# A change to a kernel

A Trainium2 kernel in raw Bass for eight cores. Each change is traced through the code before it is run; then its result is given, and at the end why.

## The inputs

From the reference program:

~~~python
D_MODEL = 1024
BATCH = 4
SEQ = 4096
DEPTH = 1
GRID_W = 64
NA_HEADS = 8
NA_HEAD_DIM = 64
NA_WIDTH = NA_HEADS * NA_HEAD_DIM
NA_WIN_ROWS = 8
NA_WIN_COLS = 16
F_GROUPS = 4
F_GROUP_DIM = 128
F_WIDTH = F_GROUPS * F_GROUP_DIM
MEM_TOKENS = 256
MEM_HEADS = 4
MEM_HEAD_DIM = 128
MEM_WIDTH = MEM_HEADS * MEM_HEAD_DIM
N_BRANCHES = 3
D_FF = 4 * D_MODEL
IN_WIDTH = 3 * NA_WIDTH + F_WIDTH + MEM_WIDTH + N_BRANCHES * D_MODEL
EPS = 1e-6
NEG_INF = -1e30
def setup_inputs(seed: int = 0) -> dict:
    key = jax.random.key(seed)
    ks = jax.random.split(key, 20)
    f32 = jnp.float32
    def w(k, shape, fan_in):
        return jax.random.normal(k, shape, f32) * (fan_in ** -0.5)
    def gain(k, n):
        return 1.0 + 0.02 * jax.random.normal(k, (n,), f32)
    return {
        "x": jax.random.normal(ks[0], (BATCH, SEQ, D_MODEL), f32),
        "mem": jax.random.normal(ks[1], (BATCH, MEM_TOKENS, D_MODEL), f32),
        "norm1_g": gain(ks[2], D_MODEL),
        "w_in": w(ks[3], (D_MODEL, IN_WIDTH), D_MODEL),
        "b_gate": 0.01 * jax.random.normal(ks[4], (N_BRANCHES * D_MODEL,), f32),
        "na_q_g": gain(ks[5], NA_HEAD_DIM),
        "na_k_g": gain(ks[6], NA_HEAD_DIM),
        "na_rpb": 0.1 * jax.random.normal(ks[7], (NA_HEADS, 2 * NA_WIN_ROWS - 1, 2 * NA_WIN_COLS - 1), f32),
        "w_na_o": w(ks[8], (NA_WIDTH, D_MODEL), NA_WIDTH),
        "w_f": w(ks[9], (F_WIDTH, D_MODEL), F_WIDTH),
        "mem_norm_g": gain(ks[10], D_MODEL),
        "w_mem_kv": w(ks[11], (D_MODEL, 2 * MEM_WIDTH), D_MODEL),
        "mem_q_g": gain(ks[12], MEM_HEAD_DIM),
        "mem_k_g": gain(ks[13], MEM_HEAD_DIM),
        "w_mem_o": w(ks[14], (MEM_WIDTH, D_MODEL), MEM_WIDTH),
        "w_out": w(ks[15], (D_MODEL, D_MODEL), D_MODEL),
        "norm2_g": gain(ks[16], D_MODEL),
        "w_ff1": w(ks[17], (D_MODEL, D_FF), D_MODEL),
        "w_ff2": w(ks[18], (D_FF, D_MODEL), D_FF),
    }
~~~

## The kernel

This version passes the check below. Parts that the changes do not touch are left out, as marked.

~~~python
from contextlib import ExitStack
import numpy as np
import ml_dtypes
import concourse.bass as bass
import concourse.mybir as mybir
from concourse.bass_utils import run_bass_kernel_spmd
F32 = mybir.dt.float32
BF16 = mybir.dt.bfloat16
AF = mybir.ActivationFunctionType
ALU = mybir.AluOpType
EPS = 1e-6
NEG = -1e30
D = 1024
SEQ = 4096
NOWN = 2048
NFR = 18
NA_NCH = 13
def na_band(tl):
    if tl < 2:
        return 0, 4, 4 * tl
    return tl - 2, 5, 8
V_G1, V_G2, V_GM, V_BG, V_QG, V_KG, V_MQG, V_MKG = 0, 8, 16, 24, 48, 49, 50, 51
NVEC = 64
NBLK = 17
MEM_BLK = 5
def _mixed(*lists):
    return [it for its in zip(*lists) for it in its]
def _tb(kind, tb):
    return [(kind, tb, hp) for hp in range(4)]
def _vt(t0, n=4):
    return [("v", t, 0) for t in range(t0, t0 + n)]
ITEMS = (_vt(0) + _tb("k", 0) + _tb("q", 0) + _mixed(_vt(4), _tb("k", 1), _tb("q", 1))
         + [("mk", 0, 0), ("mv", 0, 0), ("mk", 0, 2), ("mv", 1, 0)] + _mixed(_vt(8), _tb("k", 2), _tb("q", 2))
         + _mixed(_tb("q", 3)[:3], _tb("k", 3)[:3], _vt(12, 3)) + [("q", 3, 3), ("k", 3, 3), ("k", 4, 0), ("v", 15, 0), ("k", 4, 2)]
         + _vt(16, 2))
NORMED = [i for i, it in enumerate(ITEMS) if it[0] in ("k", "q", "mk")]
UNIT = {i: u for u, i in enumerate(NORMED)}
NU1 = len(NORMED)
LAST_MEM = ITEMS.index(("mv", 1, 0))
LAST_Q = ITEMS.index(("q", 3, 3))
SLOTS = [("f", i) for i in range(30)] + [("q", 0), ("f", 30), ("q", 1), ("f", 31)]
SUMS_AFTER = {0: 1, 5: 2, 9: 3, 13: 4, 17: 5, 21: 6, 24: 7, 26: 8, 28: 9, 31: 10, 34: 11, 37: 12, 40: 13, 43: 14, 46: 15, 49: 16}
SQ_AFTER = {3: 2, 7: 3, 10: 4, **{i: n + 1 for i, n in SUMS_AFTER.items() if 4 <= n < NBLK - 1}}
CAST_AFTER = {1: 1, 6: 2}
WU_AFTER, QZ_AFTER = (34, 41), 53
def h_block(n):
    return n if n < MEM_BLK else n - 1
def is_pair(it):
    return it[0] == "mk" or (it[0] == "k" and it[1] == 4)
BIAS_AT = len(ITEMS) - 4
def blocks_needed(it):
    kind, a, b = it
    if kind in ("mk", "mv"):
        return MEM_BLK + 1
    last = a // 2 if kind == "v" else min(2 * a + 1, 8)
    return (last if last < MEM_BLK else last + 1) + 1
SB = [0]
for _n in range(64):
    SB.append(SB[-1] + (na_band(_n % 16)[1] + 1) // 2)
SCORE_BANKS, OUT_BANKS = (0, 1, 2, 7), (3, 4)
H0, H1 = slice(0, 64), slice(64, 128)
HT_OFF = 0
R1_OFF = 32768
KT_OFF, VA_OFF, QT_OFF = R1_OFF, R1_OFF + 9216, R1_OFF + 18576
KM_OFF, VM_OFF = R1_OFF + 26768, R1_OFF + 27792
W0 = R1_OFF + 28816
ARENA = W0 + 43008
def build():
    nc = bass.Bass("TRN2", target_bir_lowering=False)
    def dram(n, s, d, kind="ExternalInput"):
        return nc.dram_tensor(n, s, d, kind=kind).ap()
# ... lines 72 to 82 left out
    vecs_d = dram("vecs", [128, NVEC], F32)
    nab_d = dram("nabias", [4, 128, 2 * NA_NCH, 128], F32)
    tab_d = dram("ftab", [128, 32, 128], BF16)
    cst_d = dram("consts", [128, 4, 128], BF16)
# ... lines 87 to 89 left out
    def wview(w):
        return w.rearrange("(k p) c -> p k c", p=128)
    st = ExitStack()
    with st:
        def sb(n, s, d):
            return st.enter_context(nc.sbuf_tensor(n, s, d))
        def sem(n):
            return st.enter_context(nc.semaphore(n))
        ar = sb("arena", [128, ARENA], BF16)
        def reg(off, n):
            return ar[:, off:off + n]
        def regf(off, n):
            return ar[:, off:off + 2 * n].bitcast(F32)
        cst = sb("cst", [128, 4, 128], BF16)
# ... lines 104 to 107 left out
        ps = [st.enter_context(nc.psum_tensor("ps%d" % i, [128, 512], F32)) for i in range(8)]
        psb = [p[:].bitcast(BF16) for p in ps]
        ident, blk64, ones, row_dft = cst[:, 0, :], cst[:, 1, :], cst[:, 2, :], cst[:, 3, :]
        HT = reg(HT_OFF, 32768).rearrange("p (k t) -> p k t", k=8)
        KT = reg(KT_OFF, 9216).rearrange("p (h t) -> p h t", h=4)
        Va = reg(VA_OFF, NFR * 520).rearrange("p (f h e) -> p f h e", f=NFR, h=8)
        QT = reg(QT_OFF, 8192).rearrange("p (h t) -> p h t", h=4)
        kmT = reg(KM_OFF, 1024).rearrange("p (h t) -> p h t", h=4)
        vm = reg(VM_OFF, 1024).rearrange("p (c d) -> p c d", c=2)
        xb = [regf(W0 + 4096 * i, 2048) for i in range(3)]
        sq = [reg(W0 + 12288 + 2048 * i, 2048) for i in range(2)]
        hm = reg(W0 + 16384, 2048).rearrange("p (k t) -> p k t", k=8)
        rs = [regf(W0 + 18432 + 512 * i, 256) for i in range(2)]
        hsq = [reg(W0 + 19456 + 512 * i, 512) for i in range(2)]
        tf = [regf(W0 + 20480 + 1024 * i, 512) for i in range(2)]
        wkv = reg(W0 + 22528, 8192).rearrange("p (k c) -> p k c", k=8)
        wqkv = [reg(W0 + 30720 + 4096 * i, 4096).rearrange("p (k c) -> p k c", k=8) for i in range(3)]
        oT = reg(W0, 8192).rearrange("p (k t) -> p k t", k=4)
        PTr = [reg(W0 + 8192 + 1280 * i, 1280) for i in range(2)]
        PTm = [reg(W0 + 10752 + 1280 * i, 1280) for i in range(3)]
        Ur = [reg(W0 + 14592 + 512 * i, 512) for i in range(2)]
        Xr = [reg(W0 + 20480 + 512 * i, 512) for i in range(4)]
        wu = reg(W0 + 22528, 4096).rearrange("p (k c) -> p k c", k=8)
        wuf = regf(W0 + 26624, 2048).rearrange("p (k c) -> p k c", k=4)
        nab = [reg(o, 3328).rearrange("p (c q) -> p c q", c=26) for o in (W0 + 26624, W0 + 15616)]
        qzf = [reg(W0 + 30720 + 4096 * i, 4096) for i in range(2)]
        qzz = [q.rearrange("p (t h q) -> p t h q", t=16, h=2) for q in qzf]
        upper = HT[:, :, 2048:4096]
        XT = upper.rearrange("p k (j e) -> p k j e", j=4)
        ftab = reg(W0 + 38912, 4096).rearrange("p (j n) -> p j n", j=32)
        wmq = reg(QT_OFF, 4096).rearrange("p (k c) -> p k c", k=8)
        mtq = [regf(QT_OFF + 4096 + 1024 * i, 512) for i in range(3)]
        omT = reg(W0 + 8192, 8192).rearrange("p (k t) -> p k t", k=4)
        mqb = [reg(W0 + 18944 + 512 * i, 512) for i in range(2)]
        pt = [reg(W0 + 25600 + 512 * i, 512) for i in range(4)]
        msq = [reg(W0 + 27648 + 512 * i, 512) for i in range(2)]
        mtf = [regf(W0 + 28672 + 1024 * i, 512) for i in range(4)]
        Z = reg(W0 + 16384, 8192).rearrange("p (m t) -> p m t", m=4)
        wg = [reg(R1_OFF + 4096 * i, 4096) for i in range(2)]
        gws = [b[:, 0:3072].rearrange("p (b k c) -> p b k c", b=3, k=8) for b in wg]
        wos = [b[:, 3072:4096].rearrange("p (b k c) -> p b k c", b=2, k=4) for b in wg]
        Wf2 = reg(R1_OFF + 8192, 4096).rearrange("p (m c) -> p m c", m=4)
        wf = reg(R1_OFF + 12288, 4096).rearrange("p (g c) -> p g c", g=4)
        cwf = reg(R1_OFF + 16384, 11 * 128).rearrange("p (n c) -> p n c", n=11)
        wout = reg(R1_OFF + 12288, 8192).rearrange("p (k c) -> p k c", k=8)
        tmpf = [regf(R1_OFF + 20480 + 1024 * i, 512) for i in range(6)]
        mT = upper
        x1 = [regf(W0 + 8192 * ((tb + 3) % 4), 4096).rearrange("p (k t) -> p k t", k=8) for tb in range(4)]
        nsq = [reg(R1_OFF + 8192 + 512 * i, 512) for i in range(4)]
        nrs = [regf(R1_OFF + 10240 + 1024 * i, 512) for i in range(2)]
        h2T = HT[:, :, 0:2048]
        ffw = [W0 + 32768, R1_OFF]
        w1s = [reg(o, 4096).rearrange("p (k c) -> p k c", k=8) for o in ffw]
        w2s = [reg(o + 4096, 4096).rearrange("p (k c) -> p k c", k=4) for o in ffw]
        aTs = [upper[:, 4 * i:4 * i + 4, :] for i in range(2)]
        WORDER = ((2, 0), (1, 1), (0, 0))
        wst = [regf(o, 4096).rearrange("p (k c) -> p k c", k=8) for o in (W0 + 22528, QT_OFF)]
        def h_rows(k, r0, n):
            return HT[:, k, r0 * 64:(r0 + n) * 64]
        d_cst = sem("d_cst")
        d_x = [sem("d_x%d" % i) for i in range(3)]
        d_xa = sem("d_xa")
        d_wa, d_wb = [sem("d_wa%d" % i) for i in range(3)], [sem("d_wb%d" % i) for i in range(3)]
        v_cw, a_cw = sem("v_cw"), sem("a_cw")
        d_wkv, d_wu = sem("d_wkv"), sem("d_wu")
        a_warm = sem("a_warm")
        v_vec2, v_one = sem("v_vec2"), sem("v_one")
        a_sq, p_ss, a_ln, a_rs, v_h = sem("a_sq"), sem("p_ss"), sem("a_ln"), sem("a_rs"), sem("v_h")
        p_it, v_it = sem("p_it"), sem("v_it")
        f_sq, f_s, f_ln, f_ex = sem("f_sq"), sem("f_s"), sem("f_ln"), sem("f_ex")
        v_wu, g_qz, v_qz = sem("v_wu"), sem("g_qz"), sem("v_qz")
        d_nab, a_nab = [sem("d_nab%d" % i) for i in range(2)], sem("a_nab")
        p_s, a_e, v_pm, p_o = sem("p_s"), sem("a_e"), sem("v_pm"), sem("p_o")
        v_r, v_on, p_ot, a_ot = sem("v_r"), sem("v_on"), sem("p_ot"), sem("a_ot")
        p_u, v_u, p_x, a_x = sem("p_u"), sem("v_u"), sem("p_x"), sem("a_x")
        d_xo = [sem("d_xo%d" % i) for i in range(4)]
        d_xt, d_tab, p_z, az, vz = sem("d_xt"), sem("d_tab"), sem("p_z"), sem("a_z"), sem("v_z")
        d_wmq, p_mq, v_mq = sem("d_wmq"), sem("p_mq"), sem("v_mq")
        m_cp, m_sq, m_s, m_ln, m_ex = sem("m_cp"), sem("m_sq"), sem("m_s"), sem("m_ln"), sem("m_ex")
        p_ms, a_me, p_mo, p_md = sem("p_ms"), sem("a_me"), sem("p_mo"), sem("p_md")
        a_ml, a_mx, v_mo = sem("a_ml"), sem("a_mx"), sem("v_mo")
        d_wf, d_cwf, p_wf, v_wf = sem("d_wf"), sem("d_cwf"), sem("p_wf"), sem("v_wf")
        d_wg, d_wout = [sem("d_wg%d" % i) for i in range(2)], sem("d_wout")
# ... lines 191 to 196 left out
        FOLD = {0: [(0, 0), (1, 1)], 1: [(2, 2), (3, 3)], 2: [(0, 4), (1, 5), (2, 6), (3, 7)], 3: [(1, 8), (2, 9), (3, 10)]}
        FOLD_FIRST, FOLD_AT = {16: (1,), 18: (5,), 19: (7,)}, {15: (0,), 16: (2,), 17: (3, 4), 18: (6,)}
        FOLD_BANK = (5, 5, 5, 6, 5, 6, 5, 6)
        ZUSE = [(0, 0, "a"), (1, 0, "v"), (2, 64, "v"), (2, 0, "v"), (3, 64, "a")]
        RING = (0, 1, 5, 6, 2, 3, 7, 4)
        def z_bank(q):
            return ps[RING[q % 8]]
        def query_bank(i):
            return ps[i - 2 if i in (2, 3) else 5]
        def score_bank(m, c):
            return ps[(2, 7)[c] if m == 0 else c]
        BR = (0, 2, 1)
        def gate_banks(idx):
            return ps[RING[(2 * idx + 4) % 8]], ps[RING[(2 * idx + 5) % 8]]
        def z_taken(e, q):
            b, i = q // 5, q % 5
            if ZUSE[i][2] == "a":
                e.wait_ge(az, 2 * b + (1 if i == 0 else 2))
            else:
                e.wait_ge(vz, 3 * b + i)
        def sync_prog(e):
            def load_wa(n):
                wi, stage = WORDER[n]
                e.dma_start(out=wst[stage][:, 0:4, :], in_=wqkv_d[wi][:, 0:4, :]).then_inc(d_wa[wi], 16)
            def load_wb(n):
                wi, stage = WORDER[n]
                e.dma_start(out=wst[stage][:, 4:8, :], in_=wqkv_d[wi][:, 4:8, :]).then_inc(d_wb[wi], 16)
            def load_block(n):
                src = memt_d if n == MEM_BLK else xt_d[h_block(n)]
                e.dma_start(out=xb[n % 3], in_=src).then_inc(d_x[n % 3], 16)
# ... lines 227 to 248 left out
            for n in range(3, NBLK):
                e.wait_ge(v_h, 8 * (n - 2))
                load_block(n)
            e.wait_ge(p_it, len(ITEMS))
            e.dma_start(out=ftab, in_=tab_d).then_inc(d_tab, 16)
            for i in range(32):
# ... lines 255 to 264 left out
            def load_x(tb):
                for h in range(2):
                    e.dma_start(out=x1[tb][:, :, h * 256:(h + 1) * 256], in_=xt_d[2 * tb + h].rearrange("p (k t) -> p k t", k=8)).then_inc(d_xr[tb], 16)
# ... lines 268 to 272 left out
            for i in range(32):
                tb, d = i // 8, i % 8
                if d % 2 == 1 and i < 30:
                    e.wait_ge(v_f2, 7 * 32 + i + 1)
                    e.dma_start(out=y[tb, :, d - 1:d + 1, :], in_=x1[tb][:, d - 1:d + 1, :]).then_inc(d_y, 16)
                elif i >= 30:
                    e.wait_ge(v_f2, 7 * 32 + i + 1)
                    e.dma_start(out=y[tb, :, d, :], in_=x1[tb][:, d, :]).then_inc(d_y, 16)
            e.wait_ge(d_y, 17 * 16)
        def gpsimd_prog(e):
            def square(i):
                if i == 0:
                    e.wait_ge(v_pm, 48)
                e.wait_ge(m_cp, i + 1)
                if i >= 2:
                    e.wait_ge(m_s, i - 1)
                e.tensor_tensor(out=msq[i % 2], in0=mtq[i % 3], in1=mtq[i % 3], op=ALU.mult).then_inc(m_sq, 1)
            e.wait_ge(v_cw, 3)
            e.wait_ge(a_cw, 3)
            e.dma_start(out=wkv, in_=wview(w_mem_kv)).then_inc(d_wkv, 16)
            e.wait_ge(p_it, LAST_MEM + 1)
            e.dma_start(out=wuf, in_=wu_d[:, 0:4, :]).then_inc(d_wu, 16)
            e.wait_ge(v_wu, 4)
            e.dma_start(out=wuf, in_=wu_d[:, 4:8, :]).then_inc(d_wu, 16)
            e.wait_ge(v_wu, 8)
            e.dma_start(out=nab[0], in_=nab_d[0]).then_inc(d_nab[0], 16)
            e.wait_ge(p_it, LAST_Q + 1)
            e.memset(qzf[0].bitcast(F32), 0.0).then_inc(g_qz, 1)
            e.wait_ge(p_it, len(ITEMS))
            e.memset(qzf[1].bitcast(F32), 0.0).then_inc(g_qz, 1)
            for hp in range(1, 4):
                if hp == 1:
                    e.wait_ge(v_it, len(ITEMS))
                    e.wait_ge(v_h, 8 * NBLK)
                else:
                    e.wait_ge(v_pm, 16 * (hp - 1))
                e.dma_start(out=nab[hp % 2], in_=nab_d[hp]).then_inc(d_nab[hp % 2], 16)
            e.wait_ge(v_qz, 8)
            e.dma_start(out=wmq, in_=wmq_d).then_inc(d_wmq, 16)
            for i in range(3):
                square(i)
            e.wait_ge(p_o, 64)
            e.dma_start(out=wf, in_=w_f.rearrange("(g p) c -> p g c", p=128)).then_inc(d_wf, 16)
            for dc in range(2):
                e.dma_start(out=wg[dc], in_=wg_d[dc]).then_inc(d_wg[dc], 16)
            for i in range(3, 16):
                square(i)
            e.wait_ge(p_z, 20)
            e.dma_start(out=w1s[0], in_=w1_d[0]).then_inc(d_w1[0], 16)
            e.dma_start(out=w2s[0], in_=w2_d[0]).then_inc(d_w2[0], 16)
# ... lines 323 to 336 left out
        def wait_bank_read(e, g):
            grp, i = g // 48, g % 48
            if i < 16:
                e.wait_ge(a_rl, 16 * grp + i + 1)
            else:
                e.wait_ge(v_f2, 32 * grp + i - 16 + 1)
        def ff_bank(g):
            return ps[RING[(g + 6) % 8]]
        def out_bank(w):
            return ps[RING[(4 + w % 6) % 8]]
        def sums_bank(tb):
            return ps[RING[2 + tb % 2]]
        def merged_mul(idx):
            return (idx // 3) * 5 + (1, 2, 4)[idx % 3]
        def tensor_prog(e):
            def token_sums(n):
# ... lines 353 to 359 left out
                for k in range(8):
                    if n == 0 and k == 4:
                        e.wait_ge(a_sq, 2)
                    ins = e.matmul(out, lhsT=ones, rhs=sq[n % 2][:, k * 256:(k + 1) * 256], start=(k == 0), stop=(k == 7))
                ins.then_inc(p_ss, 1)
            def head_sums(i):
                u = UNIT[i]
                if u >= 2:
                    e.wait_ge(f_ln, u - 1)
                e.wait_ge(f_sq, u + 1)
                mat = ones if ITEMS[i][0] == "mk" else blk64
                e.matmul(ps[5 + u % 2][:], lhsT=mat, rhs=hsq[u % 2], start=True, stop=True).then_inc(f_s, 1)
            def project(i):
                kind, a, b = it = ITEMS[i]
                out = ps[i % 5][:]
                if i >= 5:
                    e.wait_ge(v_it, i - 4)
                if i > 0:
                    e.wait_ge(v_h, 8 * blocks_needed(it))
# ... lines 379 to 385 left out
                if is_pair(it):
                    for n in (b, b + 1):
                        half = out[:, (n - b) * 256:(n - b) * 256 + 256]
                        for k in range(8):
                            if kind == "mk":
                                ins = e.matmul(half, lhsT=wkv[:, k, n * 128:(n + 1) * 128], rhs=hm[:, k, :], start=(k == 0), stop=(k == 7))
                            else:
                                ins = e.matmul(half, lhsT=wqkv[1][:, k, n * 128:(n + 1) * 128], rhs=h_rows(k, 32, 4), start=(k == 0), stop=(k == 7))
                    ins.then_inc(p_it, 1)
                    return
                for k in range(8):
# ... lines 397 to 400 left out
                    if kind == "v":
                        ins = e.matmul(out, lhsT=h_rows(k, 2 * a, 2), rhs=wqkv[2][:, k, :], start=(k == 0), stop=(k == 7))
                    elif kind == "mv":
                        ins = e.matmul(out, lhsT=hm[:, k, a * 128:(a + 1) * 128], rhs=wkv[:, k, 512:1024], start=(k == 0), stop=(k == 7))
                    else:
                        w = wqkv["qkv".index(kind)][:, k, b * 128:(b + 1) * 128]
                        ins = e.matmul(out, lhsT=w, rhs=h_rows(k, 8 * a, 8), start=(k == 0), stop=(k == 7))
                ins.then_inc(p_it, 1)
            e.wait_ge(d_cst, 32)
            token_sums(0)
            for i in range(len(ITEMS)):
                project(i)
                if i - 1 in UNIT:
# ... lines 414 to 416 left out
            def slot_in(t, half):
                kind, i = SLOTS[t]
                out = ps[5 + t % 2][:]
                if half == 0 and t >= 2:
                    was, n = SLOTS[t - 2]
                    if was == "f":
                        e.wait_ge(a_x, n + 1)
                    else:
                        e.wait_ge(m_ln, n + 1)
                if kind == "q" and half == 0:
                    e.wait_ge(d_wmq, 16)
                for k in range(4 * half, 4 * half + 4):
# ... lines 429 to 434 left out
            def slot_out(t):
                kind, i = SLOTS[t]
                out = ps[5 + t % 2][:]
                if kind == "f":
                    e.wait_ge(v_u, i + 1)
                    e.matmul(out, lhsT=row_dft, rhs=Ur[i % 2], start=True, stop=True).then_inc(p_x, 1)
                else:
                    e.wait_ge(m_sq, i + 1)
                    e.matmul(out, lhsT=ones, rhs=msq[i % 2], start=True, stop=True).then_inc(m_s, 1)
            def scores(n):
                hp, tl = n // 16, n % 16
                b0, nb, voff = na_band(tl)
                if tl == 0:
                    e.wait_ge(v_qz, 2 * hp + 2)
                for j in range(nb):
                    use = SB[n] + j // 2
                    if j % 2 == 0 and use >= 4:
                        e.wait_ge(a_e, use - 3)
                    f = b0 + j
                    ins = e.matmul(ps[SCORE_BANKS[use % 4]][:, (j % 2) * 256:(j % 2) * 256 + 256], lhsT=KT[:, hp, f * 128:(f + 1) * 128],
                                   rhs=qzz[hp % 2][:, tl].rearrange("p h q -> p (h q)"), start=True, stop=True)
                    if j % 2 == 1 or j == nb - 1:
                        ins.then_inc(p_s, 1)
            def outputs(n):
                hp, tl, par = n // 16, n % 16, n % 2
                b0, nb, voff = na_band(tl)
                e.wait_ge(v_pm, n + 1)
                if n >= 2:
                    e.wait_ge(a_ot, n - 1)
                for hh in range(2):
                    for j in range(nb):
                        ins = e.matmul(ps[OUT_BANKS[par]][:, hh * 65:(hh + 1) * 65], lhsT=PTm[n % 3][:, j * 256 + hh * 128:j * 256 + (hh + 1) * 128],
                                       rhs=Va[:, b0 + j, 2 * hp + hh, :], start=(j == 0), stop=(j == nb - 1))
                ins.then_inc(p_o, 1)
            def turn_outputs(n):
                par = n % 2
                e.wait_ge(v_on, n + 1)
                e.transpose(out=psb[OUT_BANKS[par]][:, 512:640], in_=onb[par][:], identity=ident).then_inc(p_ot, 1)
            def query_projection(i):
                h, tb = i // 4, i % 4
                if i in (2, 3):
                    e.wait_ge(a_e, 179 + i)
                elif i == 4:
                    e.wait_ge(m_ln, 2)
                else:
                    e.wait_ge(m_cp, i)
                for k in range(8):
                    ins = e.matmul(query_bank(i)[:], lhsT=wmq[:, k, h * 128:(h + 1) * 128], rhs=h_rows(k, 8 * tb, 8), start=(k == 0), stop=(k == 7))
                ins.then_inc(p_mq, 1)
            def fold_wf(q):
# ... lines 485 to 488 left out
                if q == 0:
                    e.wait_ge(m_cp, 16)
                elif q == 3:
                    e.wait_ge(m_ln, 16)
                else:
                    e.wait_ge(v_wf, q if q < 3 else q - 1)
                for n, (g, i) in enumerate(FOLD[m]):
                    ins = e.matmul(ps[FOLD_BANK[q]][:], lhsT=cwf[:, i, :], rhs=wf[:, g, half * 512:(half + 1) * 512], start=(n == 0), stop=(n == len(FOLD[m]) - 1))
                ins.then_inc(p_wf, 1)
            e.wait_ge(f_ln, NU1)
            e.wait_ge(v_h, 8 * NBLK)
            e.wait_ge(v_wu, 8)
            slot_in(0, 0)
            slot_in(0, 1)
            e.wait_ge(v_it, len(ITEMS))
            e.wait_ge(a_ln, NBLK)
            for s in range(68):
# ... lines 506 to 511 left out
                if s in (64, 65):
                    query_projection(s - 62)
                if s % 2 == 0 and s // 2 < 34 and SLOTS[s // 2][0] == "f":
                    slot_out(s // 2)
                if 3 <= s < 67:
# ... lines 517 to 519 left out
            def column_dft(q):
# ... lines 521 to 542 left out
                ins.then_inc(p_z, 1)
            e.wait_ge(a_e, SB[64])
            for i in range(2, 20):
                if 3 <= i < 15:
# ... lines 547 to 549 left out
                if 3 <= i < 17:
# ... lines 551 to 555 left out
                    e.wait_ge(m_sq, u + 1)
                    e.matmul(ps[6][:], lhsT=ones, rhs=msq[u % 2], start=True, stop=True).then_inc(m_s, 1)
                if i == 19:
                    column_dft(0)
# ... lines 560 to 574 left out
                if 2 <= i < 18:
# ... lines 576 to 581 left out
                    for c in range(2):
                        e.matmul(score_bank(m, c)[:], lhsT=kmT[:, h, c * 128:(c + 1) * 128], rhs=mqb[m % 2], start=True, stop=True).then_inc(p_ms, 1)
                for q in FOLD_AT.get(i, ()):
                    fold_wf(q)
# ... lines 586 to 616 left out
            def norm_sums(w):
                tb, d = w // 8, w % 8
                if d == 0 and tb >= 2:
                    e.wait_ge(n_ln, tb - 1)
                elif w == 0:
                    e.wait_ge(a_g, 96)
                elif w == 8:
                    e.wait_ge(v_m, 160)
                e.wait_ge(n_sq, w + 1)
                e.matmul(sums_bank(tb)[:], lhsT=ones, rhs=nsq[w % 4], start=(d == 0), stop=(d == 7)).then_inc(n_s, 1)
# ... lines 627 to 673 left out
        def scalar_prog(e):
            def token_squares(n):
                if n == 0:
                    e.wait_ge(d_xa, 16)
                    e.activation(out=sq[0][:, 0:1024], in_=xb[0][:, 0:1024], func=AF.Square).then_inc(a_sq, 1)
                    e.wait_ge(d_x[0], 16)
                    e.activation(out=sq[0][:, 1024:2048], in_=xb[0][:, 1024:2048], func=AF.Square).then_inc(a_sq, 1)
                    return
                e.wait_ge(d_x[n % 3], 16 * (n // 3 + 1))
                if n >= 2:
                    e.wait_ge(p_ss, n - 1)
                e.activation(out=sq[n % 2], in_=xb[n % 3], func=AF.Square).then_inc(a_sq, 1)
            def token_rstd(n):
                e.wait_ge(p_ss, n + 1)
                if n >= 2:
                    e.wait_ge(v_h, 8 * (n - 1))
                r = rs[n % 2]
                e.activation(out=r, in_=ps[7][:, (n % 2) * 256:(n % 2) * 256 + 256], func=AF.Ln, scale=1.0 / D, bias=EPS).then_inc(a_ln, 1)
                e.wait_ge(a_ln, n + 1)
                e.activation(out=r, in_=r, func=AF.Exp, scale=-0.5).then_inc(a_rs, 1)
            def head_squares(i):
                u = UNIT[i]
                e.wait_ge(p_it, i + 1)
                if u >= 2:
                    e.wait_ge(f_s, u - 1)
                e.activation(out=hsq[u % 2], in_=ps[i % 5][:], func=AF.Square).then_inc(f_sq, 1)
            def head_rstd(i):
                u, t = UNIT[i], tf[UNIT[i] % 2]
                inv = 1.0 / 128 if ITEMS[i][0] == "mk" else 1.0 / 64
                e.wait_ge(f_s, u + 1)
                if u >= 2:
                    e.wait_ge(v_it, NORMED[u - 2] + 1)
                e.activation(out=t, in_=ps[5 + u % 2][:], func=AF.Ln, scale=inv, bias=EPS).then_inc(f_ln, 1)
                e.wait_ge(f_ln, u + 1)
                e.activation(out=t, in_=t, func=AF.Exp, scale=-0.5).then_inc(f_ex, 1)
            def cast_w(n):
                wi, stage = WORDER[n]
                e.wait_ge(d_wb[wi], 16)
                e.activation(out=wqkv[wi][:, 4:8, :], in_=wst[stage][:, 4:8, :], func=AF.Copy).then_inc(a_cw, 1)
            def bias_exp(hp, piece):
                if piece == 0:
                    e.wait_ge(d_nab[hp % 2], 16 * (hp // 2 + 1))
                c = slice(*((0, 7), (7, 14), (14, 20), (20, 26))[piece])
                e.activation(out=nab[hp % 2][:, c, :], in_=nab[hp % 2][:, c, :], func=AF.Exp).then_inc(a_nab, 1)
            e.dma_start(out=cst[:], in_=cst_d).then_inc(d_cst, 16)
            e.dma_start(out=vec[:], in_=vecs_d).then_inc(d_cst, 16)
# ... lines 720 to 738 left out
            def query_ln(u):
                t1 = mtf[u % 2]
                if u >= 2:
                    e.wait_ge(v_mq, u - 1)
                e.wait_ge(m_s, u + 1)
                e.activation(out=t1, in_=ps[5 if u < 2 else 6][:], func=AF.Ln, scale=1.0 / 128, bias=EPS).then_inc(m_ln, 1)
            def query_rstd(u):
                t1 = mtf[u % 2]
                e.wait_ge(m_ln, u + 1)
                e.activation(out=t1, in_=t1, func=AF.Exp, scale=-0.5).then_inc(m_ex, 1)
            for s in range(68):
                if s == 62:
                    query_ln(0)
                if s >= 4:
                    n = s - 4
                    hp, tl, par = n // 16, n % 16, n % 2
                    e.wait_ge(p_ot, n + 1)
                    e.activation(out=oT[:, hp, tl * 128:(tl + 1) * 128], in_=psb[OUT_BANKS[par]][:, 512:640], func=AF.Copy).then_inc(a_ot, 1)
                if s < 64:
                    n, tl, par = s, s % 16, s % 2
# ... lines 759 to 761 left out
                    for bi in range((nb + 1) // 2):
                        use = SB[n] + bi
                        ncol = min(512, (nb - 2 * bi) * 256)
                        e.wait_ge(p_s, use + 1)
                        e.activation(out=PTr[par][:, bi * 512:bi * 512 + ncol], in_=ps[SCORE_BANKS[use % 4]][:, 0:ncol], func=AF.Exp).then_inc(a_e, 1)
                if s == 62:
                    query_rstd(0)
# ... lines 769 to 809 left out
            for idx in range(96):
# ... lines 811 to 815 left out
                e.wait_ge(p_g, idx + 1)
                e.activation(out=tmpf[3 * (setn % 2) + pos], in_=gate_banks(idx)[0][:], func=AF.Sigmoid, bias=vec[:, bcol:bcol + 1]).then_inc(a_g, 1)
            def norm_rstd(tb):
                r = nrs[tb % 2]
                if tb >= 2:
                    e.wait_ge(v_ht, 8 * (tb - 1))
                e.wait_ge(n_s, 8 * tb + 8)
                e.activation(out=r, in_=sums_bank(tb)[:], func=AF.Ln, scale=1.0 / D, bias=EPS).then_inc(n_ln, 1)
                e.wait_ge(n_ln, tb + 1)
                e.activation(out=r, in_=r, func=AF.Exp, scale=-0.5).then_inc(n_rs, 1)
# ... lines 826 to 861 left out
        def vector_prog(e):
            def token_scale(n):
                e.wait_ge(a_rs, n + 1)
                gcol = V_GM if n == MEM_BLK else V_G1
                b = h_block(n)
                for k in range(8):
                    dst = hm[:, k, :] if n == MEM_BLK else HT[:, k, 256 * b:256 * b + 256]
                    e.scalar_tensor_tensor(out=dst, in0=xb[n % 3][:, k * 256:(k + 1) * 256], scalar=vec[:, gcol + k:gcol + k + 1],
                                           in1=rs[n % 2], op0=ALU.mult, op1=ALU.mult).then_inc(v_h, 1)
            def take(i):
                kind, a, b = it = ITEMS[i]
                src = ps[i % 5][:]
                if kind == "v":
                    e.wait_ge(p_it, i + 1)
                    e.tensor_copy(out=Va[:, a, :, 0:64], in_=src.rearrange("p (h d) -> p h d", h=8)).then_inc(v_it, 1)
                    return
                if kind == "mv":
                    e.wait_ge(p_it, i + 1)
                    e.tensor_copy(out=vm[:, a, :], in_=src).then_inc(v_it, 1)
                    return
                u = UNIT[i]
                e.wait_ge(f_ex, u + 1)
                t = tf[u % 2]
                if kind == "mk":
                    dst, gain = kmT[:, b:b + 2, :], vec[:, V_MKG:V_MKG + 1]
                elif is_pair(it):
                    dst, gain = KT[:, b:b + 2, 2048:2304], vec[:, V_KG:V_KG + 1]
                elif kind == "k":
                    dst, gain = KT[:, b, a * 512:a * 512 + 512], vec[:, V_KG:V_KG + 1]
                else:
                    dst, gain = QT[:, b, a * 512:a * 512 + 512], vec2[:, 0:1]
                if is_pair(it):
                    src, t = src.rearrange("p (b t) -> p b t", b=2), t.rearrange("p (b t) -> p b t", b=2)
                if it == ("q", 0, 0):
                    e.wait_ge(v_cw, 2)
                    e.wait_ge(a_cw, 2)
                e.scalar_tensor_tensor(out=dst, in0=src, scalar=gain, in1=t, op0=ALU.mult, op1=ALU.mult).then_inc(v_it, 1)
            e.memset(vec2[:, 2:3], 1.0).then_inc(v_one, 1)
            e.memset(Va[:, :, :, 64:65], 1.0).then_inc(v_one, 1)
# ... lines 901 to 903 left out
            e.wait_ge(v_vec2, 2)
            e.wait_ge(v_one, 2)
            def fold_wu(half):
                e.wait_ge(d_wu, 16 * (half + 1))
                w = wu[:, 4 * half:4 * half + 4, :]
                A, B = wuf[:, :, 0:256], wuf[:, :, 256:512]
                A4, B4 = A.rearrange("p k (g i) -> p k g i", g=4), B.rearrange("p k (g i) -> p k g i", g=4)
                e.tensor_tensor(out=w[:, :, 0:256], in0=A, in1=B, op=ALU.add).then_inc(v_wu, 1)
                e.tensor_tensor(out=w[:, :, 260:512].rearrange("p k (g i) -> p k g i", g=4), in0=A4[:, :, :, 1:64], in1=B4[:, :, :, 1:64], op=ALU.subtract).then_inc(v_wu, 1)
                e.wait_ge(v_wu, 4 * half + 1)
                e.tensor_copy(out=w[:, :, 0:256:64], in_=A[:, :, 0:256:64]).then_inc(v_wu, 1)
                e.tensor_copy(out=w[:, :, 256:260], in_=B[:, :, 0:256:64]).then_inc(v_wu, 1)
            def copy_queries(hp):
                for hh, pr in enumerate((H0, H1)):
                    e.tensor_copy(out=qzz[hp % 2][pr, :, hh, :], in_=QT[pr, hp, :].rearrange("p (t q) -> p t q", t=16)).then_inc(v_qz, 1)
            def cast_w(n):
                wi, stage = WORDER[n]
                e.wait_ge(d_wa[wi], 16)
                e.tensor_copy(out=wqkv[wi][:, 0:4, :], in_=wst[stage][:, 0:4, :]).then_inc(v_cw, 1)
            cast_w(0)
            token_scale(0)
            for i in range(len(ITEMS)):
                if i - 1 in UNIT:
                    take(i - 1)
                if i not in UNIT:
                    take(i)
                if i in SUMS_AFTER:
                    token_scale(SUMS_AFTER[i])
                if i in CAST_AFTER:
                    cast_w(CAST_AFTER[i])
                if i in WU_AFTER:
                    fold_wu(WU_AFTER.index(i))
                if i == QZ_AFTER:
                    e.wait_ge(g_qz, 1)
                    e.wait_ge(v_it, LAST_Q + 1)
                    copy_queries(0)
            def copy_mem_queries(i, bank):
                e.wait_ge(p_mq, i + 1)
                if i >= 3:
                    e.wait_ge(m_sq, i - 2)
                    e.wait_ge(v_mq, i - 2)
                e.tensor_copy(out=mtq[i % 3], in_=bank[:]).then_inc(m_cp, 1)
            def scale_mem_queries(u):
                e.wait_ge(m_ex, u + 1)
                if u >= 2:
                    e.wait_ge(p_ms, 2 * (u - 1))
                e.wait_ge(m_cp, u + 1)
                e.scalar_tensor_tensor(out=mqb[u % 2], in0=mtq[u % 3], scalar=vec2[:, 1:2], in1=mtf[u % 2], op0=ALU.mult, op1=ALU.mult).then_inc(v_mq, 1)
            for s in range(67):
                if s % 2 == 0 and SLOTS[s // 2][0] == "q":
                    copy_mem_queries(SLOTS[s // 2][1], ps[5 + s // 2 % 2])
                elif s % 2 == 0:
                    i = SLOTS[s // 2][1]
                    e.wait_ge(p_u, i + 1)
# ... lines 958 to 960 left out
                if s >= 3:
                    n = s - 3
                    par = n % 2
                    pov = ps[OUT_BANKS[par]][:, 0:130].rearrange("p (h e) -> p h e", h=2)
                    e.wait_ge(p_o, n + 1)
                    e.reciprocal(out=rc[:, 2 * par:2 * par + 2], in_=pov[:, :, 64]).then_inc(v_r, 1)
                    if n >= 2:
                        e.wait_ge(p_ot, n - 1)
                    e.wait_ge(v_r, n + 1)
                    e.tensor_tensor(out=onb[par][:].rearrange("p (h d) -> p h d", h=2), in0=pov[:, :, 0:64],
                                    in1=rc[:, 2 * par:2 * par + 2].unsqueeze(2).to_broadcast([128, 2, 64]), op=ALU.mult).then_inc(v_on, 1)
                if s < 64:
                    n, hp, tl, par = s, s // 16, s % 16, s % 2
                    b0, nb, voff = na_band(tl)
                    if tl == 0:
                        e.wait_ge(a_nab, 4 * hp + 4)
                    e.wait_ge(a_e, SB[n + 1])
                    if n >= 3:
                        e.wait_ge(p_o, n - 2)
                    e.tensor_tensor(out=PTm[n % 3][:, 0:nb * 256], in0=PTr[par][:, 0:nb * 256],
                                    in1=nab[hp % 2][:, 2 * voff:2 * (voff + nb), :].rearrange("p c q -> p (c q)"), op=ALU.mult).then_inc(v_pm, 1)
                    if tl == 4 and hp < 3:
                        if hp == 0:
                            e.wait_ge(g_qz, 2)
                        else:
                            e.wait_ge(p_s, SB[16 * hp])
                        copy_queries(hp + 1)
                if s == 64:
                    scale_mem_queries(0)
                if s in (65, 66):
                    copy_mem_queries(s - 63, query_bank(s - 63))
            scale_mem_queries(1)
            def store_wf(q):
                m, half = q // 2, q % 2
                e.wait_ge(p_wf, q + 1)
                e.tensor_copy(out=Wf2[:, m, half * 512:(half + 1) * 512], in_=ps[FOLD_BANK[q]][:]).then_inc(v_wf, 1)
            for i in range(3, 21):
                for q in FOLD_FIRST.get(i, ()) if i < 19 else ():
                    store_wf(q)
# ... lines 1000 to 1022 left out
            for idx in range(96):
                setn, pos = idx // 3, idx % 3
                dc, tb = setn // 4, setn % 4
                acc, sg = tmpf[3 * (setn % 2)], tmpf[3 * (setn % 2) + pos]
                e.wait_ge(a_g, idx + 1)
                e.wait_ge(p_y, idx + 1)
                e.tensor_tensor(out=sg, in0=sg, in1=gate_banks(idx)[1][:], op=ALU.mult).then_inc(v_m, 1)
                done += 1
                if pos == 0:
                    continue
                e.wait_ge(v_m, done)
                dst = acc if pos == 1 else mT[:, dc, tb * 512:(tb + 1) * 512]
                e.tensor_tensor(out=dst, in0=acc, in1=sg, op=ALU.add).then_inc(v_m, 1)
                done += 1
            def normed(tb, d):
                e.wait_ge(n_rs, tb + 1)
                e.scalar_tensor_tensor(out=h2T[:, d, tb * 512:(tb + 1) * 512], in0=x1[tb][:, d, :], scalar=vec[:, V_G2 + d:V_G2 + d + 1],
                                       in1=nrs[tb % 2], op0=ALU.mult, op1=ALU.mult).then_inc(v_ht, 1)
            for w in range(32):
# ... lines 1042 to 1044 left out
                e.wait_ge(p_x1, w + 1)
                e.tensor_tensor(out=x1[tb][:, d, :], in0=out_bank(w)[:], in1=x1[tb][:, d, :], op=ALU.add).then_inc(v_x1, 1)
                if tb >= 1 and d >= 4:
                    normed(tb - 1, 2 * d - 8)
# ... lines 1049 to 1051 left out
            for grp in range(8):
                for i in range(32):
# ... lines 1054 to 1056 left out
                    if grp >= 1:
                        e.wait_ge(v_f2, 32 * (grp - 1) + i + 1)
                    e.tensor_tensor(out=x1[tb][:, d, :], in0=ff_bank(g)[:], in1=x1[tb][:, d, :], op=ALU.add).then_inc(v_f2, 1)
        with nc.Block() as block:
            @block.tensor
            def _(e):
                tensor_prog(e)
            @block.scalar
            def _(e):
                scalar_prog(e)
            @block.vector
            def _(e):
                vector_prog(e)
            @block.gpsimd
            def _(e):
                gpsimd_prog(e)
            @block.sync
            def _(e):
                sync_prog(e)
    return nc
def _grid_rows(hf):
    r = np.arange(64)
    return r if hf == 0 else 63 - r
def _na_table(rpb, hf):
    rpb = np.asarray(rpb, np.float32)
    row = _grid_rows(hf)
    tab = np.full((8, NA_NCH, 128, 128), NEG, np.float32)
    loc, col = np.arange(128) // 64, np.arange(128) % 64
    cs = np.clip(col - 8, 0, 48)
    for tl in (0, 1, 5):
        b0, nb, voff = na_band(tl)
        qrow = row[2 * tl + loc]
        rs = np.clip(qrow - 4, 0, 56)
        for j in range(nb):
            krow = row[2 * (b0 + j) + loc]
            dr = krow[:, None] - qrow[None, :]
            rowok = (krow[:, None] >= rs[None, :]) & (krow[:, None] < rs[None, :] + 8)
            colok = (col[:, None] >= cs[None, :]) & (col[:, None] < cs[None, :] + 16)
            dri = np.clip(dr + 7, 0, 14)
            dci = np.clip(col[:, None] - col[None, :], -15, 15) + 15
            tab[:, voff + j] = np.where((rowok & colok)[None], rpb[:, dri, dci], NEG)
    tab = tab.reshape(4, 2, NA_NCH, 128, 128).transpose(0, 3, 2, 1, 4).reshape(4, 128, 2 * NA_NCH, 128)
    return np.ascontiguousarray(tab)
def _bf16(a):
    return np.ascontiguousarray(a.astype(np.float32)).astype(ml_dtypes.bfloat16)
def _row_dft(hf):
    out = np.zeros((64, 2, 2, 2, 32))
    r, j = _grid_rows(hf)[:, None], np.arange(32)[None, :]
    ang = 2.0 * np.pi * ((r * j) % 64) / 64.0
    im = -np.sin(ang)
    im[:, 0] = np.where(r[:, 0] % 2 == 0, 1.0, -1.0)
    for c in range(2):
        out[:, c, c, 0] = np.cos(ang)
        out[:, c, c, 1] = im
    return out.reshape(128, 128)
def _column_dft(hf):
    c = np.arange(64, dtype=np.int64)[:, None]
    k2 = _grid_rows(hf)[:32].astype(np.int64)[None, :]
    out = np.zeros((2, 64, 32, 2, 2, 32))
    for j in range(32):
        for h in range(2):
# ... lines 1118 to 1125 left out
            out[0, :, j, 1, h], out[1, :, j, 1, h] = -si, s * co
    return _bf16(out.reshape(128, 32, 128))
def _fold_tables():
    m = np.arange(128)
    nrm = 1.0 / np.sqrt(4096.0 * 128.0)
    full = np.zeros((4, 128, 512))
    for g in range(4):
        for i in range(64):
            full[g, :, g * 64 + i] = np.cos(2.0 * np.pi * ((m * i) % 128) / 128.0) * nrm
        full[g, :, 256 + g] = np.where(m % 2 == 0, 1.0, -1.0) * nrm
        for i in range(1, 64):
            full[g, :, 260 + g * 63 + i - 1] = np.sin(2.0 * np.pi * ((m * i) % 128) / 128.0) * nrm
    pick = [(0, 0), (1, 0), (2, 1), (3, 1), (0, 2), (1, 2), (2, 2), (3, 2), (1, 3), (2, 3), (3, 3)]
    return _bf16(np.stack([full[g][:, c * 128:(c + 1) * 128] for g, c in pick], axis=1))
def _consts(hf):
    c = np.zeros((128, 4, 128))
    c[:, 0] = np.eye(128)
    c[:64, 1, :64] = 1.0
    c[64:, 1, 64:] = 1.0
    c[:, 2] = 1.0
    c[:, 3] = _row_dft(hf)
    return _bf16(c)
def _vecs(norm1_g, norm2_g, mem_norm_g, b_gate, na_q_g, na_k_g, mem_q_g, mem_k_g):
    v = np.zeros((128, NVEC), np.float32)
    v[:, V_G1:V_G1 + 8] = np.asarray(norm1_g, np.float32).reshape(8, 128).T
    v[:, V_G2:V_G2 + 8] = np.asarray(norm2_g, np.float32).reshape(8, 128).T
    v[:, V_GM:V_GM + 8] = np.asarray(mem_norm_g, np.float32).reshape(8, 128).T
    v[:, V_BG:V_BG + 24] = np.asarray(b_gate, np.float32).reshape(24, 128).T
    v[:, V_QG] = np.tile(np.asarray(na_q_g, np.float32), 2)
    v[:, V_KG] = np.tile(np.asarray(na_k_g, np.float32), 2)
    v[:, V_MQG] = np.asarray(mem_q_g, np.float32)
    v[:, V_MKG] = np.asarray(mem_k_g, np.float32)
    return v
def _chunks(w):
    return np.ascontiguousarray(w.reshape(-1, 128, w.shape[1]).transpose(1, 0, 2))
# ... lines 1161 to 1193 left out
_NC_CACHE = {}
def kernel(**inputs):
    maps = make_in_maps(**inputs)
    if "nc" not in _NC_CACHE:
        _NC_CACHE["nc"] = build()
    nc = _NC_CACHE["nc"]
    res = run_bass_kernel_spmd(nc, maps, core_ids=list(range(8)))
    out = np.zeros((4, SEQ, D), np.float32)
    for c in range(8):
        b, hf = c // 2, c % 2
        own = np.asarray(res.results[c]["y"]).transpose(0, 3, 2, 1).reshape(32, 64, D)
        out[b].reshape(64, 64, D)[_grid_rows(hf)[:32]] = own
    return out
~~~

## The check

Each version is built for the chip and then run in the instruction-level simulator with its race detector on. The run must end, and the outputs must be finite and agree with the reference within bounds. A version can fail by a data race, a semaphore race, a deadlock, NaN or inf, wrong values, a read of memory that it has not written, or a refusal by the build. The simulator fills memory that was never written with NaN and refuses most reads of bytes that still belong to an earlier tile. The race detector takes semaphore waits and drains, with what follows from them, as order. Queue order serves between TensorE's matmuls and transposes, except in the row-tile case below; on another engine it does not order a compute instruction's write after an earlier compute instruction's read, whatever the distance. It also counts as data races, when nothing orders them, two engines on one PSUM bank and 32-partition quadrant, reads included; two matmuls from different row tiles of one tiling mode into one bank and quadrant; and two Pool instructions in which different Q7 cores both read or both write the same 16 partitions, the cores being counted from each operand's start partition. A wait on an engine's compute instruction covers its earlier compute instructions. Most reads of SBUF or PSUM bytes last written under another tensor's name are refused, padding included.

## Change 1, to the kernel above

~~~diff
--- before.py
+++ after.py
@@ -37,12 +37,11 @@
 UNIT = {i: u for u, i in enumerate(NORMED)}
 NU1 = len(NORMED)
 LAST_MEM = ITEMS.index(("mv", 1, 0))
-LAST_Q = ITEMS.index(("q", 3, 3))
 SLOTS = [("f", i) for i in range(30)] + [("q", 0), ("f", 30), ("q", 1), ("f", 31)]
 SUMS_AFTER = {0: 1, 5: 2, 9: 3, 13: 4, 17: 5, 21: 6, 24: 7, 26: 8, 28: 9, 31: 10, 34: 11, 37: 12, 40: 13, 43: 14, 46: 15, 49: 16}
 SQ_AFTER = {3: 2, 7: 3, 10: 4, **{i: n + 1 for i, n in SUMS_AFTER.items() if 4 <= n < NBLK - 1}}
 CAST_AFTER = {1: 1, 6: 2}
-WU_AFTER, QZ_AFTER = (34, 41), 53
+WU_AFTER = (34, 41)
 def h_block(n):
     return n if n < MEM_BLK else n - 1
 def is_pair(it):
@@ -54,6 +53,12 @@
         return MEM_BLK + 1
     last = a // 2 if kind == "v" else min(2 * a + 1, 8)
     return (last if last < MEM_BLK else last + 1) + 1
+def score_place(n, j, hh):
+    return (SB[n] + 1 - hh, 128 * j) if j < 4 else (SB[n] + 2, 128 * hh)
+def prob_place(j, hh):
+    return 512 * (1 - hh) + 128 * j if j < 4 else 1024 + 128 * hh
+def fifths(n):
+    return sum(na_band(m % 16)[1] == 5 for m in range(n + 1))
 SB = [0]
 for _n in range(64):
     SB.append(SB[-1] + (na_band(_n % 16)[1] + 1) // 2)
@@ -130,13 +135,11 @@
         wu = reg(W0 + 22528, 4096).rearrange("p (k c) -> p k c", k=8)
         wuf = regf(W0 + 26624, 2048).rearrange("p (k c) -> p k c", k=4)
         nab = [reg(o, 3328).rearrange("p (c q) -> p c q", c=26) for o in (W0 + 26624, W0 + 15616)]
-        qzf = [reg(W0 + 30720 + 4096 * i, 4096) for i in range(2)]
-        qzz = [q.rearrange("p (t h q) -> p t h q", t=16, h=2) for q in qzf]
         upper = HT[:, :, 2048:4096]
         XT = upper.rearrange("p k (j e) -> p k j e", j=4)
         ftab = reg(W0 + 38912, 4096).rearrange("p (j n) -> p j n", j=32)
         wmq = reg(QT_OFF, 4096).rearrange("p (k c) -> p k c", k=8)
-        mtq = [regf(QT_OFF + 4096 + 1024 * i, 512) for i in range(3)]
+        mtq = [regf(W0 + 34816 + 1024 * i, 512) for i in range(3)]
         omT = reg(W0 + 8192, 8192).rearrange("p (k t) -> p k t", k=4)
         mqb = [reg(W0 + 18944 + 512 * i, 512) for i in range(2)]
         pt = [reg(W0 + 25600 + 512 * i, 512) for i in range(4)]
@@ -175,7 +178,7 @@
         a_sq, p_ss, a_ln, a_rs, v_h = sem("a_sq"), sem("p_ss"), sem("a_ln"), sem("a_rs"), sem("v_h")
         p_it, v_it = sem("p_it"), sem("v_it")
         f_sq, f_s, f_ln, f_ex = sem("f_sq"), sem("f_s"), sem("f_ln"), sem("f_ex")
-        v_wu, g_qz, v_qz = sem("v_wu"), sem("g_qz"), sem("v_qz")
+        v_wu, p_s5 = sem("v_wu"), sem("p_s5")
         d_nab, a_nab = [sem("d_nab%d" % i) for i in range(2)], sem("a_nab")
         p_s, a_e, v_pm, p_o = sem("p_s"), sem("a_e"), sem("v_pm"), sem("p_o")
         v_r, v_on, p_ot, a_ot = sem("v_r"), sem("v_on"), sem("p_ot"), sem("a_ot")
@@ -296,10 +299,6 @@
             e.dma_start(out=wuf, in_=wu_d[:, 4:8, :]).then_inc(d_wu, 16)
             e.wait_ge(v_wu, 8)
             e.dma_start(out=nab[0], in_=nab_d[0]).then_inc(d_nab[0], 16)
-            e.wait_ge(p_it, LAST_Q + 1)
-            e.memset(qzf[0].bitcast(F32), 0.0).then_inc(g_qz, 1)
-            e.wait_ge(p_it, len(ITEMS))
-            e.memset(qzf[1].bitcast(F32), 0.0).then_inc(g_qz, 1)
             for hp in range(1, 4):
                 if hp == 1:
                     e.wait_ge(v_it, len(ITEMS))
@@ -307,7 +306,7 @@
                 else:
                     e.wait_ge(v_pm, 16 * (hp - 1))
                 e.dma_start(out=nab[hp % 2], in_=nab_d[hp]).then_inc(d_nab[hp % 2], 16)
-            e.wait_ge(v_qz, 8)
+            e.wait_ge(p_s, SB[32])
             e.dma_start(out=wmq, in_=wmq_d).then_inc(d_wmq, 16)
             for i in range(3):
                 square(i)
@@ -444,16 +443,23 @@
             def scores(n):
                 hp, tl = n // 16, n % 16
                 b0, nb, voff = na_band(tl)
-                if tl == 0:
-                    e.wait_ge(v_qz, 2 * hp + 2)
-                for j in range(nb):
-                    use = SB[n] + j // 2
-                    if j % 2 == 0 and use >= 4:
+                order = [(j, hh) for j in range(4) for hh in (1, 0)]
+                if nb == 5:
+                    order = [(4, 0)] + order + [(4, 1)]
+                seen = set()
+                for j, hh in order:
+                    use, pos = score_place(n, j, hh)
+                    if use not in seen and use >= 4:
                         e.wait_ge(a_e, use - 3)
-                    f = b0 + j
-                    ins = e.matmul(ps[SCORE_BANKS[use % 4]][:, (j % 2) * 256:(j % 2) * 256 + 256], lhsT=KT[:, hp, f * 128:(f + 1) * 128],
-                                   rhs=qzz[hp % 2][:, tl].rearrange("p h q -> p (h q)"), start=True, stop=True)
-                    if j % 2 == 1 or j == nb - 1:
+                    seen.add(use)
+                    if (j, hh) == (4, 1):
+                        e.wait_ge(p_s5, fifths(n))
+                    pr, f = (H0, H1)[hh], b0 + j
+                    ins = e.matmul(ps[SCORE_BANKS[use % 4]][:, pos:pos + 128], lhsT=KT[pr, hp, f * 128:(f + 1) * 128],
+                                   rhs=QT[pr, hp, tl * 128:(tl + 1) * 128], start=True, stop=True, tile_position=(hh * 64, 0))
+                    if (j, hh) == (4, 0):
+                        ins.then_inc(p_s5, 1)
+                    elif j == 3 or j == 4:
                         ins.then_inc(p_s, 1)
             def outputs(n):
                 hp, tl, par = n // 16, n % 16, n % 2
@@ -463,7 +469,7 @@
                     e.wait_ge(a_ot, n - 1)
                 for hh in range(2):
                     for j in range(nb):
-                        ins = e.matmul(ps[OUT_BANKS[par]][:, hh * 65:(hh + 1) * 65], lhsT=PTm[n % 3][:, j * 256 + hh * 128:j * 256 + (hh + 1) * 128],
+                        ins = e.matmul(ps[OUT_BANKS[par]][:, hh * 65:(hh + 1) * 65], lhsT=PTm[n % 3][:, prob_place(j, hh):prob_place(j, hh) + 128],
                                        rhs=Va[:, b0 + j, 2 * hp + hh, :], start=(j == 0), stop=(j == nb - 1))
                 ins.then_inc(p_o, 1)
             def turn_outputs(n):
@@ -913,9 +919,6 @@
                 e.wait_ge(v_wu, 4 * half + 1)
                 e.tensor_copy(out=w[:, :, 0:256:64], in_=A[:, :, 0:256:64]).then_inc(v_wu, 1)
                 e.tensor_copy(out=w[:, :, 256:260], in_=B[:, :, 0:256:64]).then_inc(v_wu, 1)
-            def copy_queries(hp):
-                for hh, pr in enumerate((H0, H1)):
-                    e.tensor_copy(out=qzz[hp % 2][pr, :, hh, :], in_=QT[pr, hp, :].rearrange("p (t q) -> p t q", t=16)).then_inc(v_qz, 1)
             def cast_w(n):
                 wi, stage = WORDER[n]
                 e.wait_ge(d_wa[wi], 16)
@@ -933,10 +936,6 @@
                     cast_w(CAST_AFTER[i])
                 if i in WU_AFTER:
                     fold_wu(WU_AFTER.index(i))
-                if i == QZ_AFTER:
-                    e.wait_ge(g_qz, 1)
-                    e.wait_ge(v_it, LAST_Q + 1)
-                    copy_queries(0)
             def copy_mem_queries(i, bank):
                 e.wait_ge(p_mq, i + 1)
                 if i >= 3:
@@ -979,12 +978,6 @@
                         e.wait_ge(p_o, n - 2)
                     e.tensor_tensor(out=PTm[n % 3][:, 0:nb * 256], in0=PTr[par][:, 0:nb * 256],
                                     in1=nab[hp % 2][:, 2 * voff:2 * (voff + nb), :].rearrange("p c q -> p (c q)"), op=ALU.mult).then_inc(v_pm, 1)
-                    if tl == 4 and hp < 3:
-                        if hp == 0:
-                            e.wait_ge(g_qz, 2)
-                        else:
-                            e.wait_ge(p_s, SB[16 * hp])
-                        copy_queries(hp + 1)
                 if s == 64:
                     scale_mem_queries(0)
                 if s in (65, 66):
@@ -1095,8 +1088,14 @@
             dri = np.clip(dr + 7, 0, 14)
             dci = np.clip(col[:, None] - col[None, :], -15, 15) + 15
             tab[:, voff + j] = np.where((rowok & colok)[None], rpb[:, dri, dci], NEG)
-    tab = tab.reshape(4, 2, NA_NCH, 128, 128).transpose(0, 3, 2, 1, 4).reshape(4, 128, 2 * NA_NCH, 128)
-    return np.ascontiguousarray(tab)
+    tab = tab.reshape(4, 2, NA_NCH, 128, 128).transpose(0, 3, 2, 1, 4)
+    out = np.zeros((4, 128, 2 * NA_NCH, 128), np.float32)
+    for tl in (0, 1, 5):
+        _, nb, voff = na_band(tl)
+        for j in range(nb):
+            for hh in range(2):
+                out[:, :, 2 * voff + prob_place(j, hh) // 128] = tab[:, :, voff + j, hh]
+    return out
 def _bf16(a):
     return np.ascontiguousarray(a.astype(np.float32)).astype(ml_dtypes.bfloat16)
 def _row_dft(hf):
~~~

### Trace

1. Hunks, in order.
- `LAST_Q`, `QZ_AFTER` removed. `score_place`, `prob_place`, `fifths` added.
- `qzf`/`qzz` (W0+30720..38912) removed. `mtq` moves from QT_OFF+4096 to W0+34816..37888.
- `v_qz`, `g_qz` dropped; `p_s5` added.
- Pool: two memsets and two `p_it` waits gone. The `wmq` load now waits `p_s >= SB[32]` instead of `v_qz >= 8`.
- `scores`: 64-row matmuls per head, straight from `QT`, new order and banks. `outputs`: `PTm` offset from `prob_place`.
- Vector: `copy_queries`, its three call places and their waits removed.
- `_na_table`: bias columns permuted into 26 slots.

2. Layout through exp, bias and output. `score_place` puts j<4 of hh=1 in use SB[n] at 128j, of hh=0 in use SB[n]+1, and j=4 in use SB[n]+2 at 128hh. The exp copies use bi to `PTr` at 512bi, with `ncol` 512, 512 (and 256 when nb=5). So hh=1 lands at 128j, hh=0 at 512+128j, and j=4 at 1024+128hh. `prob_place` gives exactly these: (3,0) is 896, ending at 1024 = nb*256 for nb=4; (4,1) is 1152, ending at 1280. All columns read were written.

3. Bias table. `tab` after the transpose is (4, key, 13, hh, q). Slots start at 2*voff = 0, 8, 16 with 8, 8, 10 pieces, filling 26 once each. The Vector multiply reads `2*voff:2*(voff+nb)` flat, the same order as `PTr`. `nab_d` is F32 [4,128,26,128], which is the shape of `out`. Values agree.

4. Count of `p_s`. For nb=4 the increments fall on (3,1) and (3,0): two, as SB advances. For nb=5, (4,0) goes to `p_s5`, then (3,1), (3,0), (4,1) raise `p_s`: three. n=0: 1, 2. n=2: SB=4, so 5, 6, 7. n=63: SB=181, ending at 184 = SB[64] (four times 2·2+14·3). The scalar wait `use + 1` therefore meets the bank it reads. Could (3,0) finish before (3,1), being on another row tile? The Trainium skill's TensorE page says matmuls start and end in program order even across packed tiles, so the counts mean what they say.

5. Row tiles in one bank. hh=0 and hh=1 take rows 0–63 and 64–127 and may run together. For j<4 their banks differ: at n=2, use 4 (ps[0]) for hh=1 and use 5 (ps[1]) for hh=0. For j=4 both write use 6 (ps[2]). That is the dangerous pair, since the PSUM page of the Trainium skill says two row tiles in one bank collide. Is it ordered? `e.wait_ge(p_s5, fifths(n))` precedes (4,1); at n=2 `fifths` is 1 and (4,0) has incremented to 1; at n=18 it is 15 after fourteen from hp 0; at n=63 it is 56. Only (4,0) of the same n can bring the value there. Closed by that wait, which targets an instruction issued earlier on the queue, so it cannot hang.

6. Bank reuse. Each use is tested at its first matmul: `a_e >= use - 3`. At n=2 the order begins with use 6, waiting 3 (exp of use 2, same bank), then use 4 waiting 1, use 5 waiting 2. For n=63: use 183 waits 180, 181 waits 178, 182 waits 179. Each releases the exp of use−4, which itself waited for that bank's last matmul. For a j=4 bank this is (4,1), behind (4,0). So a change of row tile between successive uses of a bank is ordered as well.

7. Does the early j=4 wait deadlock? At n it asks for SB[n]-1 exps, all of uses belonging to n-1 or earlier, whose matmuls were issued in earlier `scores` calls. Old `scores(n)` reached the same maximum wait in the same call. Nothing issued later in `scores(n)` is needed for it.

8. Operands. `KT[pr, hp, ...]` and `QT[pr, hp, ...]` start at partition 0 or 64, matching `tile_position=(hh * 64, 0)`; both are bf16, the output covers 128 partitions and 128 columns. The maximum f is 13+4 = 17, ending at 2304, the width of `KT`. The former zero halves added nothing to a score, so a 64-row contraction gives the same value. Each matmul is start and stop, so bits cleared in a bank cannot damage another group.

9. Who orders the `QT` writes before these new reads? `v_qz` is gone, but Tensor still does `e.wait_ge(v_it, len(ITEMS))` before the s loop. `take` writes every `QT` and `KT` piece with `v_it`, so all are covered.

10. Overwriting `QT`. `wmq` spans 4096 elements, exactly hp 0 and 1 of `QT`. SB[32]=92 arrives with (4,1) of n=31, the last read of those halves; earlier H0 matmuls have completed by program order. hp 2 and 3 occupy the other 4096 elements. `tmpf` and `wout` come much later, after all scores.

11. New `mtq` range W0+34816..37888. It lies in `wqkv[1]`, read last by the k items. Vector's first copy waits `p_mq`, issued on Tensor after all projections. `nab[0]` ends at 29952, `mtf` at 32768, `x1` at 32768, `ftab` begins at 38912: disjoint.

12. But `w1s[0]` (32768..36864) and `w2s[0]` (36864..40960) overlap it. Can their DMA arrive while mtq is still read? It waits `p_z >= 20`. Tensor waits `m_sq >= u+1` before each sums matmul, so all Pool squares are done before the column DFTs, which start at i=19. The Vector reader, `scale_mem_queries`, writes `mqb`, which memory scores read at i ≤ 17. The matching `v_mq` wait lies in left-out lines 576–581; the data dependency was there already. With `mqb` consumed before `column_dft(0)`, `p_z` 20 covers it.

13. Removed Pool and Vector waits. The `nab[1]` load (15616..18944) replaces parts of `sq[1]`, `hm`, `rs[0]`. It retains `v_it >= len(ITEMS)` and `v_h >= 8*NBLK`, which imply the projections, token sums and scales are complete. Vector's lost `g_qz` waits protected only qzz. `PTm` over `xb[2]` and `sq[0]` is ordered by `a_e`, behind Tensor, which waited for `v_h`. `square(0)` still waits `v_pm >= 48` for `msq` over `nab[0]`. `v_qz` and `g_qz` have no printed user left.

14. Tail banks. `query_projection(2)` uses ps[0], last use 180, and waits 181; (3) uses ps[1], last use 181, and waits 182. SB is unchanged, so both still fit.

15. No fault found. The riskiest access is the (4,1) matmul sharing a bank with (4,0) from the other row tile, closed by `e.wait_ge(p_s5, fifths(n))`; next is `mtq` beneath the feed-forward weights, closed by `e.wait_ge(p_z, 20)`. The remaining doubt is in the left-out lines. The forecast is a pass.

Verdict before the run: it passes the check (chance of passing: 88 in 100).

### Result

The version passed the check. It also gave the right result on a Trainium2 chip.

## Why change 1 passed

A near version failed with a data race:

~~~text
PsumBankConflict: PSUM bank conflict (core 0): PE WRITE(ps2) and the earlier PE WRITE(ps2) both use PSUM bank 2, partitions 0-31, and nothing orders them: the earlier instruction is PE instruction #694 and engine PE is only synchronized with PE instructions through #680. PSUM collision: two Tensor Engine matmuls from different row tiles (stationary operands at SBUF partitions 0 and 64, tiling mode 64x128) write the same PSUM bank quadrant (partitions 0-127 and 0-127) without ordering. The PE array runs different row tiles of one tiling mode concurrently; on trn2 this is NRT error 1004 (PSUM_COLLISION) at 4 or more fp32 columns per matmul and silently wrong sums at 1-2 columns.
[cut]
~~~

From that version to this one:

~~~diff
--- before.py
+++ after.py
@@ -55,7 +55,9 @@
     return (last if last < MEM_BLK else last + 1) + 1
 def score_place(n, j, hh):
-    return (SB[n] + hh, 128 * j) if j < 4 else (SB[n] + 2, 128 * hh)
+    return (SB[n] + 1 - hh, 128 * j) if j < 4 else (SB[n] + 2, 128 * hh)
 def prob_place(j, hh):
-    return 512 * hh + 128 * j if j < 4 else 1024 + 128 * hh
+    return 512 * (1 - hh) + 128 * j if j < 4 else 1024 + 128 * hh
+def fifths(n):
+    return sum(na_band(m % 16)[1] == 5 for m in range(n + 1))
 SB = [0]
 for _n in range(64):
@@ -177,5 +179,5 @@
         p_it, v_it = sem("p_it"), sem("v_it")
         f_sq, f_s, f_ln, f_ex = sem("f_sq"), sem("f_s"), sem("f_ln"), sem("f_ex")
-        v_wu = sem("v_wu")
+        v_wu, p_s5 = sem("v_wu"), sem("p_s5")
         d_nab, a_nab = [sem("d_nab%d" % i) for i in range(2)], sem("a_nab")
         p_s, a_e, v_pm, p_o = sem("p_s"), sem("a_e"), sem("v_pm"), sem("p_o")
@@ -442,14 +444,22 @@
                 hp, tl = n // 16, n % 16
                 b0, nb, voff = na_band(tl)
-                for j in range(nb):
-                    f = b0 + j
-                    for hh, pr in enumerate((H0, H1)):
-                        use, pos = score_place(n, j, hh)
-                        if j in (0, 4) and pos in (0, hh * 128 if j == 4 else 0) and use >= 4:
-                            e.wait_ge(a_e, use - 3)
-                        ins = e.matmul(ps[SCORE_BANKS[use % 4]][:, pos:pos + 128], lhsT=KT[pr, hp, f * 128:(f + 1) * 128],
-                                       rhs=QT[pr, hp, tl * 128:(tl + 1) * 128], start=True, stop=True, tile_position=(hh * 64, 0))
-                        if j == 3 or (j == 4 and hh == 1):
-                            ins.then_inc(p_s, 1)
+                order = [(j, hh) for j in range(4) for hh in (1, 0)]
+                if nb == 5:
+                    order = [(4, 0)] + order + [(4, 1)]
+                seen = set()
+                for j, hh in order:
+                    use, pos = score_place(n, j, hh)
+                    if use not in seen and use >= 4:
+                        e.wait_ge(a_e, use - 3)
+                    seen.add(use)
+                    if (j, hh) == (4, 1):
+                        e.wait_ge(p_s5, fifths(n))
+                    pr, f = (H0, H1)[hh], b0 + j
+                    ins = e.matmul(ps[SCORE_BANKS[use % 4]][:, pos:pos + 128], lhsT=KT[pr, hp, f * 128:(f + 1) * 128],
+                                   rhs=QT[pr, hp, tl * 128:(tl + 1) * 128], start=True, stop=True, tile_position=(hh * 64, 0))
+                    if (j, hh) == (4, 0):
+                        ins.then_inc(p_s5, 1)
+                    elif j == 3 or j == 4:
+                        ins.then_inc(p_s, 1)
             def outputs(n):
                 hp, tl, par = n // 16, n % 16, n % 2
~~~

Each head's score matmul now contracts 64 rows from partition 0 or 64, so the two heads are different row tiles. The message and the Trainium skill's PSUM page give the rule: two such matmuls must not write one bank and quadrant unordered. For j < 4, `score_place` gives the heads separate banks. For j = 4 both write bank `SB[n] + 2`; at n = 2 that is use 6, `ps[2]`. `(4, 0)` is issued first and raises `p_s5`; `(4, 1)` comes last, behind `e.wait_ge(p_s5, fifths(n))`. The count is 1 at n = 2 and 56 at n = 63, so only that n's own `(4, 0)` can satisfy it. Successive uses of a bank are ordered by `a_e`.

The near version issued `(4, 0)` and `(4, 1)` back to back into one bank. Between them stood only a second `e.wait_ge(a_e, use - 3)`, the same wait that `(4, 0)` had already passed, and `(4, 0)` raised no semaphore, so nothing ordered the pair. Its message names two PE writes to `ps2` from partitions 0 and 64, mode 64x128. It does not say which matmuls they are; among the score matmuls it can only be the j = 4 pair of one n, since wherever else two heads share a bank an `a_e` wait covers the earlier matmul, and the only new wait in the repair stands between that pair. The kernel before change 1 used full-height `KT` with zero-padded `qzz`, so there was one row tile and queue order sufficed.

The trace in hindsight. The forecast was right. Step 5 decided it: it singled out the j = 4 pair and closed it with the `p_s5` wait, with counts 1, 15 and 56 that recount correctly. One false detail, without effect: step 1's "its three call places" should be two, `copy_queries(0)` and `copy_queries(hp + 1)`. Step 12 rested partly on left-out lines for the `v_mq` wait before the memory scores; the pass settles for the simulator that `mtq` is free when the feed-forward weights arrive. The chip's right result is stated separately.

To carry over. When full-height matmuls are split into row tiles at partitions 0 and 64, find each PSUM bank and quadrant that both tiles write and require a wait or an explicit drain between them, because TensorE queue order does not serve across row tiles of one tiling mode in one bank and quadrant.
